# A change to a kernel

A Trainium2 kernel in Tile for eight cores. Each change is traced through the code before it is run; then its result is given, and at the end why.

## The inputs

From the reference program:

~~~python
D_MODEL = 1024
BATCH = 1
SEQ = 512
DEPTH = 1
D_MIX = D_MODEL
POOL_WIDTH = D_MIX // 4
POOL_WINDOWS = (2, 4, 8, 16)
POOL_GROUP = POOL_WIDTH // len(POOL_WINDOWS)
ATT_WIDTH = D_MIX - POOL_WIDTH
HEAD_DIM = 64
N_ATT_HEADS = ATT_WIDTH // HEAD_DIM
DILATED_GROUPS = ((128, 1), (512, 4), (2048, 16))
ATT_BLOCK = 128
N_BUCKETS = 32
MAX_DISTANCE = 2048
N_EXPERTS = 32
TOP_K = 4
D_FF = D_MODEL
SWIGLU_LIMIT = 7.0
SWIGLU_ALPHA = 1.702
MOE_BLOCK = 128
RMS_EPS = 1e-5
NEG_INF = -1e30
kernel_name = 'hybrid_pool_dilated_attn_moe'
_drawn_inputs = setup_float32
def setup_float32(seed: int = 0) -> dict:
    key = jax.random.key(0)
    ks = jax.random.split(key, 16)
    f32 = jnp.float32
    n_in = POOL_WIDTH + 3 * ATT_WIDTH
    nrm = lambda k, shape, scale: jax.random.normal(k, shape, f32) * scale
    return {
        'x': jax.random.normal(ks[0], (BATCH, SEQ, D_MODEL), f32),
        'norm1_g': 1.0 + nrm(ks[1], (DEPTH, D_MODEL), 0.05),
        'w_in': nrm(ks[2], (DEPTH, D_MODEL, n_in), D_MODEL ** -0.5),
        'pool_w': nrm(ks[3], (DEPTH, len(POOL_WINDOWS), POOL_GROUP, POOL_GROUP), POOL_GROUP ** -0.5),
        'pool_scale': 1.0 + nrm(ks[4], (DEPTH, POOL_WIDTH), 0.1),
        'rel_bias': nrm(ks[5], (N_BUCKETS, N_ATT_HEADS), 0.5),
        'w_out': nrm(ks[6], (DEPTH, D_MIX, D_MODEL), D_MIX ** -0.5),
        'norm2_g': 1.0 + nrm(ks[7], (DEPTH, D_MODEL), 0.05),
        'router_w': nrm(ks[8], (DEPTH, D_MODEL, N_EXPERTS), D_MODEL ** -0.5),
        'router_b': nrm(ks[9], (DEPTH, N_EXPERTS), 0.01),
        'w_gate_up': nrm(ks[10], (DEPTH, N_EXPERTS, D_MODEL, 2 * D_FF), D_MODEL ** -0.5),
        'b_gate_up': nrm(ks[11], (DEPTH, N_EXPERTS, 2 * D_FF), 0.02),
        'w_down': nrm(ks[12], (DEPTH, N_EXPERTS, D_FF, D_MODEL), D_FF ** -0.5),
        'b_down': nrm(ks[13], (DEPTH, N_EXPERTS, D_MODEL), 0.02),
        'final_g': 1.0 + nrm(ks[14], (D_MODEL,), 0.05),
    }
def setup_float32(seed=0):
    import zlib
    import numpy as np
    out = dict(_drawn_inputs(seed))
    spreads = {}
    factors = {'b_gate_up': 5.538, 'b_down': 6.299}
    for name, (base, spread) in spreads.items():
        noise = np.random.default_rng([zlib.crc32(name.encode()), seed]).standard_normal(out[name].shape)
        drawn = base * np.exp(spread * noise) if base else spread * noise
        out[name] = __import__('jax').numpy.asarray(drawn.astype(out[name].dtype))
    for name, factor in factors.items():
        out[name] = (out[name] * factor).astype(out[name].dtype)
    return out
def setup_inputs():
    return {k: jnp.asarray(v).astype(jnp.bfloat16) for k, v in setup_float32(0).items()}
~~~

## The kernel

This version passes the check below.

~~~python
import math
from contextlib import ExitStack
import ml_dtypes
import numpy as np
import concourse.bass as bass
import concourse.tile as tile
from concourse import mybir
from concourse.kernels.custom_comms.operand import get_peer_info
from concourse.libnrt import ArmIdentity
BF = mybir.dt.bfloat16
F32 = mybir.dt.float32
HF = mybir.dt.float16
ALU = mybir.AluOpType
ACT = mybir.ActivationFunctionType
AX = mybir.AxisListType
G8 = [list(range(8))]
CORES = ("core_a", "core_b", "hbm")
CAP = 96
EPS = 1e-5
NEG = -30000.0
WBUFS = 13
DEPTH = 4
N0, N1 = 18, 21
BUCKET_STARTS = [*range(16), 16, 22, 30, 40, 54, 73, 99, 134, 182, 246, 332, 450]
def input_shard_spec():
    return {
        "w_gate_up": (None, CORES, None, None),
        "b_gate_up": (None, CORES, None),
        "w_down": (None, CORES, None, None),
    }
def _bf(a):
    return np.asarray(a, np.float32).astype(ml_dtypes.bfloat16)
def _bias_rows():
    m = np.zeros((34, 640), np.float32)
    for j in range(639):
        delta = 511 - j
        if delta < 0:
            m[32, j] = NEG
            continue
        bucket = max(b for b, s in enumerate(BUCKET_STARTS) if s <= delta)
        m[bucket, j] = 1.0
        mult = (delta <= 128) + (delta % 4 == 0) + (delta % 16 == 0)
        if mult == 0:
            m[32, j] = NEG
        else:
            hi = float(_bf(math.log(mult)))
            m[32, j] = hi
            m[33, j] = math.log(mult) - hi
    return _bf(m)
def _pool_bands():
    out = np.zeros((8, 128, 3, 128), np.float32)
    for c in range(8):
        w = (2, 4, 8, 16)[c // 2]
        for s in range(128):
            for t in range(128):
                if 0 <= t - s < w:
                    out[c, s, 0, t] = 1.0 / min(t + 1, w)
                    out[c, s, 1, t] = 1.0 / w
                if t == s:
                    out[c, s, 0, t] -= 1.0
                    out[c, s, 1, t] -= 1.0
                if t + 128 - s < w:
                    out[c, s, 2, t] = 1.0 / w
    return _bf(out)
def _const_bf():
    eye = np.eye(128, dtype=np.float32)
    return _bf(np.concatenate([eye, eye[::-1]], axis=1))
def kernel(tc, ins, outs):
    with ExitStack() as es:
        _Kernel(tc, ins, outs, es).run()
class _Kernel:
    def __init__(self, tc, ins, outs, es):
        self.tc, self.nc, self.ins, self.out = tc, tc.nc, ins, outs[0]
        self.pool = es.enter_context(tc.sbuf_pool(name="main", bufs=1))
        self.wp = es.enter_context(tc.sbuf_pool(name="wts", bufs=1))
        self.psp = es.enter_context(tc.psum_pool(name="ps", bufs=1))
        self.drp = es.enter_context(tc.tile_pool(name="dr", bufs=1, space=bass.MemoryType.DRAM))
    def T(self, shape, dt, name, **kw):
        return self.pool.tile(shape, dt, name=name, **kw)
    def PS(self, dt=F32, last=False):
        return self.psp.tile([128, 512 if dt == F32 else 1024], dt, tag="pl" if last else "ps", bufs=1 if last else 7, name="ps")
    def run(self):
        with self.tc.manual_schedule(engines={mybir.EngineType.PE, mybir.EngineType.SP, mybir.EngineType.Pool}):
            self.body()
    def exchange(self, dst, src, **pattern):
        tc = self.tc
        with tc.collective(replica_groups=G8, shared_outs=[dst], sems=1) as cc:
            (s0,) = cc.sems
            inc = cc.remote_dma_broadcast_einops(dst, src, remote_sem=s0, **pattern)
            cc.wait_inc(s0, inc, acquire=[dst])
    def stream(self):
        ins = self.ins
        for i in range(16):
            e, j = divmod(i, 4)
            t = self.gu[e, j] = self.wp.tile([128, 8, 2, 256], BF, tag="w", bufs=WBUFS, name="gu")
            src = ins["w_gate_up"][0, e].rearrange("(k p) c -> p k c", p=128)
            for g in range(2):
                for kh in range(2):
                    yield self.wdma(t[:, 4 * kh:4 * kh + 4, g, :], src[:, 4 * kh:4 * kh + 4, g * 1024 + 256 * j:g * 1024 + 256 * j + 256])
        for i in range(8):
            q, e2 = divmod(i, 2)
            t = self.wp.tile([128, 2, 8, 256], BF, tag="w", bufs=WBUFS, name="wd")
            for ee in range(2):
                e = 2 * e2 + ee
                self.wd[q, e] = t[:, ee]
                src = ins["w_down"][0, e].rearrange("(f p) c -> p f c", p=128)
                for fh in range(2):
                    yield self.wdma(t[:, ee, 4 * fh:4 * fh + 4, :], src[:, 4 * fh:4 * fh + 4, q * 256:(q + 1) * 256])
    def weights(self, upto, after=None):
        while len(self.wq) < upto and next(self.wgen, None) is not None:
            if after is not None:
                self.dep(self.wq[-1], after.ins, "turn")
                after = None
    def dep(self, later, earlier, reason):
        self.tc.add_manual_dep(later, earlier.name, mybir.DependencyInfo(mybir.DependencyClass.Sync, mybir.DependencyReason.DATA), reason=reason)
    def wdma(self, dst, src):
        d = self.nc.sync.dma_start(out=dst, in_=src)
        if len(self.wq) >= DEPTH:
            self.dep(d.ins, self.wq[-DEPTH], "pace")
        self.wq.append(d.ins)
        return d
    def body(self):
        tc, nc, ins, out = self.tc, self.nc, self.ins, self.out
        T, PS = self.T, self.PS
        PE, DVE, SC, POOL, SP = nc.tensor, nc.vector, nc.scalar, nc.gpsimd, nc.sync
        self.gu, self.wd, self.wq, self.wgen = {}, {}, [], self.stream()
        SLOW = dict(allow_slow_non_contiguous=True)
        cbf_d = nc.inline_tensor(_const_bf(), name="cbf")
        oh_d = nc.inline_tensor(_bias_rows(), name="onehot")
        band_d = nc.inline_tensor(_pool_bands(), name="bands")
        def ids(eng):
            pid = eng.partition_id()
            grp = eng.snap(pid // 2)
            odd = eng.snap(pid % 2)
            return pid, grp, odd, eng.snap(grp * 3 + odd * 2), eng.snap(grp * 3 + 1)
        wz = T([128, 512], BF, "wz")
        DVE.memset(wz[:], 0.0)
        mhalf = T([128, 1], F32, "mhalf")
        POOL.memset(mhalf[:], -0.5)
        onesf = T([128, 128], F32, "onesf")
        POOL.memset(onesf[:], 1.0)
        lw = T([34, 2], BF, "lw")
        DVE.memset(lw[:], 1.0)
        ones = T([128, 128], BF, "ones")
        DVE.memset(ones[:], 1.0)
        cbf = T([128, 256], BF, "cbf_s")
        SC.dma_start(out=cbf[:], in_=cbf_d[:, :])
        rowsb = T([8, 128], BF, "rowsb")
        SC.dma_start(out=rowsb[0:8, :], in_=ins["norm1_g"][0].rearrange("(k p) -> k p", p=128))
        xall = T([128, 4, 1024], BF, "xall", tag="s2")
        for i in range(4):
            SP.dma_start(out=xall[:, i, :], in_=ins["x"][0, i * 128:(i + 1) * 128, :])
        ident, flip = cbf[:, 0:128], cbf[:, 128:256]
        wraw = T([128, 8, 416], BF, "wraw", tag="s4")
        win = ins["w_in"][0].rearrange("(k p) c -> p k c", p=128)
        pid, grp, odd, hA, hB = ids(SP)
        for o, src, n in ((0, hA * 64 + 256, 64), (64, hB * 64 + 256, 64), (128, hA * 64 + 1024, 64), (192, hB * 64 + 1024, 64),
                          (256, hA * 64 + 1792, 64)):
            SP.dma_start(out=wraw[:, :, o:o + n], in_=win[:, :, bass.ds(src, n)])
        ppid, pgrp, podd, pA, pB = ids(POOL)
        POOL.dma_start(out=lw[0:32, 0:1], in_=ins["rel_bias"][:, bass.ds(pA, 1)], **SLOW)
        POOL.dma_start(out=lw[0:32, 1:2], in_=ins["rel_bias"][:, bass.ds(pB, 1)], **SLOW)
        oh = T([34, 640], BF, "oh")
        POOL.dma_start(out=oh[:], in_=oh_d[:, :])
        identh = T([128, 128], HF, "identh")
        DVE.tensor_copy(identh[:], ident)
        identf = T([128, 128], F32, "identf")
        DVE.tensor_copy(identf[:], ident)
        pfill = PS(last=True)
        def fill(n, cols=512, bank=pfill):
            for _ in range(n):
                PE.matmul(bank[:, :cols], wz[:, 0:128], wz[:, :cols], start=True, stop=True)
        fill(6)
        g1c = T([128, 8], F32, "g1c")
        prow = PS(BF)
        pxT = [PS(BF) for _ in range(4)]
        ss = T([128, 4], F32, "ss")
        ms = T([128, 4], F32, "ms")
        rs = T([128, 4], F32, "rs1")
        diag = T([128, 4, 128], F32, "diag", tag="sgd")
        bline = self.drp.tile([2, 640], HF, name="bline")
        line = T([2, 640], HF, "line")
        for i in range(4):
            for k in range(8):
                PE.transpose(pxT[k // 2][:, (k % 2) * 512 + i * 128:(k % 2) * 512 + i * 128 + 128], xall[:, i, k * 128:(k + 1) * 128], ident)
            if i == 0:
                PE.transpose(prow[:, 0:8], rowsb[0:8, :], ident[0:8, 0:8])
                DVE.tensor_copy(g1c[:], prow[:, 0:8])
            junk = T([128, 1024], BF, "junk", bufs=2)
            if i == 2:
                DVE.scalar_tensor_tensor(junk[:], xall[:, i, :], 1.0, xall[:, i, :], op0=ALU.mult, op1=ALU.mult, accum_out=ss[:, i:i + 1])
            else:
                SC.activation(junk[:], xall[:, i, :], ACT.Square, accum_out=ss[:, i:i + 1])
            POOL.tensor_scalar(ms[:, i:i + 1], ss[:, i:i + 1], 1.0 / 1024.0, EPS, op0=ALU.mult, op1=ALU.add)
            POOL.tensor_tensor(rs[:, i:i + 1], ms[:, i:i + 1], mhalf[:], op=ALU.pow)
            POOL.tensor_scalar(diag[:, i, :], identf[:], rs[:, i:i + 1], None, op0=ALU.mult)
        for c0, n in ((0, 512), (512, 128)):
            ps = PS()
            PE.matmul(ps[0:2, :n], lw[:], oh[:, c0:c0 + n], start=True, stop=True)
            DVE.tensor_copy(line[:, c0:c0 + n], ps[0:2, :n])
        SP.dma_start(out=bline[:], in_=line[:])
        for o, src, n in ((320, hB * 64 + odd * 32 + 1792, 32), (352, grp * 64, 64)):
            SP.dma_start(out=wraw[:, :, o:o + n], in_=win[:, :, bass.ds(src, n)])
        self.weights(2)
        tab = T([128, 2, 512], HF, "tab")
        SP.dma_start(out=tab[:], in_=bass.AP(tensor=bline[:].tensor, offset=0, ap=[[1, 128], [640, 2], [1, 512]]))
        hT = T([128, 8, 512], HF, "hT", tag="s1")
        for k in range(8):
            pv = pxT[k // 2][:, (k % 2) * 512:(k % 2) * 512 + 512]
            if k % 2:
                SC.activation(hT[:, k, :], pv, ACT.Copy, scale=g1c[:, k:k + 1])
            else:
                DVE.tensor_scalar(hT[:, k, :], pv, g1c[:, k:k + 1], None, op0=ALU.mult)
        rows2 = T([72, 128], BF, "rows2")
        band = T([128, 3, 128], BF, "band")
        POOL.dma_start(out=band[:], in_=band_d[bass.ds(ppid, 1)].rearrange("a p b t -> p (a b) t"))
        plw = T([64, 32], BF, "plw")
        POOL.dma_start(out=plw[:], in_=ins["pool_w"][0][bass.ds(pgrp, 1), :, bass.ds(podd * 32, 32)].rearrange("a p d -> p (a d)"), **SLOW)
        pscb = T([128, 1], BF, "pscb")
        DVE.memset(pscb[:], 1.0)
        POOL.dma_start(out=pscb[96:128, :], in_=ins["pool_scale"][0, bass.ds(ppid * 32, 32)].rearrange("(p a) -> p a", a=1), **SLOW)
        psc = T([128, 1], F32, "psc")
        wo = T([128, 8, 1024], BF, "wo", tag="s3")
        wod = ins["w_out"][0]
        wo2 = wod[256:1024, :].rearrange("(p h c) n -> h c p n", p=4, h=3, c=64)
        wos = wo[:].rearrange("q (p o) n -> q p o n", o=2)
        SP.dma_start(out=wos[0:64, :, 0, :], in_=wo2[0])
        SP.dma_start(out=wos[0:64, :, 1, :], in_=wo2[2])
        SP.dma_start(out=wos[64:96, :, 0, :], in_=wo2[1, 0:32])
        SP.dma_start(out=wos[64:96, :, 1, :], in_=wo2[1, 32:64])
        SP.dma_start(out=wo[96:128, :, :], in_=wod[0:256, :].rearrange("(r c) n -> c r n", c=32))
        self.weights(N0)
        xo = T([128, 512], BF, "xo")
        g2b = T([128, 512], BF, "g2b")
        gfb = T([128, 512], BF, "gfb")
        gain = T([1, 2, 1024], BF, "gain", tag="s5")
        POOL.dma_start(out=gain[0:1, 0, :], in_=ins["norm2_g"][0:1, :])
        POOL.dma_start(out=gain[0:1, 1, :], in_=ins["final_g"][:].rearrange("(a c) -> a c", a=1))
        for h in range(2):
            hs = slice(64 * h, 64 * h + 64)
            cs = slice(512 * h, 512 * h + 512)
            POOL.dma_start(out=xo[hs, :], in_=ins["x"][0, bass.ds(ppid * 64, 64), cs])
        rw = T([128, 8, 32], BF, "rw")
        POOL.dma_start(out=rows2[64:72, :], in_=ins["norm2_g"][0].rearrange("(k p) -> k p", p=128))
        POOL.dma_start(out=rows2[0:64, :], in_=ins["b_gate_up"][0].rearrange("e (f p) -> (e f) p", p=128))
        POOL.dma_start(out=rw[:], in_=ins["router_w"][0].rearrange("(k p) e -> p k e", p=128))
        rb = T([128, 32], BF, "rb")
        POOL.dma_start(out=rb[:], in_=ins["router_b"][0].partition_broadcast(128))
        bdn = T([32, 1024], BF, "bdn")
        POOL.dma_start(out=bdn[:], in_=ins["b_down"][0])
        upper = T([128, CAP], BF, "upper", tag="j2")
        POOL.affine_select(out=upper[:], in_=ones[:, 0:CAP], compare_op=ALU.is_ge, fill=0.0, base=0, pattern=[[1, CAP]], channel_multiplier=-1)
        tri = T([64, 2, 64], BF, "tri")
        POOL.affine_select(out=tri[:], in_=ones[0:64, :].rearrange("p (a b) -> p a b", a=2), compare_op=ALU.is_gt, fill=0.0, base=0, pattern=[[0, 2], [1, 64]], channel_multiplier=-1)
        POOL.tensor_copy(psc[:], pscb[:])
        rec = T([128, 8, 64], HF, "rec")
        every = T([128, 8, 512], BF, "every", tag="s2")
        gall = T([128, 8, 4], BF, "gall")
        rall = T([128, 8, 1], F32, "rall")
        block = ExitStack()
        cc = block.enter_context(tc.collective(replica_groups=G8, shared_outs=[rec[:], every[:], gall[:], rall[:]], sems=4))
        qs = T([128, 512], BF, "qs")
        ks = T([128, 512], BF, "ks")
        psq, psk, prs = PS(), PS(), PS()
        fill(2)
        for k in range(8):
            PE.matmul(psq[:], wraw[:, k, 0:128], hT[:, k, :], start=k == 0, stop=k == 7)
            if k % 2:
                i = k // 2
                PE.matmul(prs[:, i * 128:(i + 1) * 128], onesf[:], diag[:, i, :], start=True, stop=True)
        rsb = T([128, 512], F32, "rsb", tag="hn", bufs=2)
        SC.copy(rsb[:], prs[:])
        for k in range(8):
            PE.matmul(psk[:], wraw[:, k, 128:256], hT[:, k, :], start=k == 0, stop=k == 7)
        DVE.scalar_tensor_tensor(qs[:], psq[:], 0.125, rsb[:], op0=ALU.mult, op1=ALU.mult)
        DVE.tensor_tensor(ks[:], psk[:], rsb[:], op=ALU.mult)
        mix = PS()
        items = [(i, h) for i in (3, 2, 1, 0) for h in range(2)]
        vu = T([128, 4, 160], HF, "vu")
        st = {}
        def scores(n):
            i, h = items[n]
            w = 128 * (i + 1)
            rows = slice(64 * h, 64 * h + 64)
            ps = PS()
            PE.matmul(ps[:, :w], qs[rows, i * 128:(i + 1) * 128], ks[rows, 0:w], start=True, stop=False)
            PE.matmul(ps[:, :w], flip, tab[:, h, 384 - 128 * i:512], start=False, stop=True)
            nm = T([128, 1], F32, "nm", bufs=4)
            DVE.tensor_reduce(nm[:], ps[:, :w], AX.X, ALU.max, negate=True)
            pr = T([128, 512], HF, "pr", bufs=4)
            ll = T([128, 1], F32, "ll", bufs=4)
            SC.activation(pr[:, :w], ps[:, :w], ACT.Exp, bias=nm[:], accum_out=ll[:])
            rl = T([128, 1], F32, "rl", bufs=4)
            DVE.reciprocal(rl[:], ll[:])
            DVE.tensor_scalar(pr[:, :w], pr[:, :w], rl[:], None, op0=ALU.mult)
            st[n] = pr
        def transposes(n):
            i, h = items[n]
            w = 128 * (i + 1)
            pr = st[n]
            pt = PS(HF)
            for j in range(i + 1):
                PE.transpose(pt[:, j * 128:(j + 1) * 128], pr[:, j * 128:(j + 1) * 128], identh[:])
            pts = T([128, 512], HF, "pts", bufs=3)
            (DVE.tensor_copy if h else SC.copy)(pts[:, :w], pt[:, :w])
            st[n] = pts
        def values(n):
            i, h = items[n]
            dv = slice(0, 64) if h == 0 else slice(64, 96)
            for j in range(i + 1):
                PE.matmul(mix[dv, i * 128:(i + 1) * 128], vu[:, j, dv], st[n][:, j * 128:(j + 1) * 128], start=j == 0, stop=j == i)
        mine = T([128, 8, 64], HF, "mine")
        mixv = mix[:].rearrange("p (s t) -> p s t", s=8)
        def evac(i):
            DVE.tensor_scalar(mine[:, 2 * i:2 * i + 2, :], mixv[:, 2 * i:2 * i + 2, :], psc[:], None, op0=ALU.mult)
        def vproj(ih):
            ps = PS()
            for ii in range(2):
                i = 2 * ih + ii
                for k in range(8):
                    PE.matmul(ps[:, ii * 160:ii * 160 + 160], hT[:, k, i * 128:(i + 1) * 128], wraw[:, k, 256:416], start=k == 0, stop=k == 7)
            DVE.tensor_tensor(vu[:, 2 * ih:2 * ih + 2, :], ps[:, 0:320].rearrange("p (a b) -> p a b", a=2),
                              rs[:, 2 * ih:2 * ih + 2].unsqueeze(2).to_broadcast([128, 2, 160]), op=ALU.mult)
        vproj(0)
        for n in range(2):
            scores(n)
        vproj(1)
        for n in range(2, 4):
            scores(n)
        psb = PS()
        for i in range(4):
            PE.matmul(psb[0:64, i * 128:(i + 1) * 128], vu[:, i, 96:160], band[:, 0 if i == 0 else 1, :], start=True, stop=i == 0)
            if i:
                PE.matmul(psb[0:64, i * 128:(i + 1) * 128], vu[:, i - 1, 96:160], band[:, 2, :], start=False, stop=True)
        pooled = T([64, 512], HF, "pooled")
        SC.copy(pooled[:], psb[0:64, :])
        for n in range(8):
            transposes(n)
            fill(2, 256)
            if n + 4 < 8:
                scores(n + 4)
            if n == 1:
                PE.matmul(mix[96:128, :], plw[:], pooled[:], start=True, stop=True, tile_position=(0, 96))
            if n:
                values(n - 1)
            if n in (2, 4, 6):
                evac(4 - n // 2)
        values(7)
        evac(0)
        fill(4)
        send0 = cc.remote_dma_broadcast_einops(rec[:], mine[:], remote_sem=cc.sems[0], rearrange="R P S F -> S P R F")
        cc.wait_inc(cc.sems[0], send0, acquire=[rec[:]])
        self.weights(N1, cc.last_trigger)
        pair = T([128, 2, 64], F32, "pair")
        POOL.tensor_tensor(pair[:, 0, :], identf[:, 0:64], identf[:, 64:128], op=ALU.add)
        POOL.tensor_scalar(pair[:, 0, :], pair[:, 0, :], 1.0 / 1024.0, None, op0=ALU.mult)
        POOL.tensor_copy(pair[:, 1, :], pair[:, 0, :])
        pairv = pair[:].rearrange("p a b -> p (a b)")
        iota = T([128, CAP], BF, "iota")
        pio = PS()
        PE.matmul(pio[:, 0:CAP], ones[0:CAP, :], upper[0:CAP, :], start=True, stop=True)
        SC.copy(iota[:], pio[:, 0:CAP])
        for n, to in enumerate((g2b, gfb)):
            pgb = PS()
            for h in range(2):
                PE.matmul(pgb[64 * h:64 * h + 64, :], ones[0:1, 0:64], gain[0:1, n, 512 * h:512 * h + 512], start=True, stop=True)
            (DVE.tensor_copy if n else SC.copy)(to[:], pgb[:])
        prow = PS(BF)
        PE.transpose(prow[:, 0:72], rows2[:], ident[0:72, 0:72])
        cols = T([128, 72], F32, "cols")
        SC.copy(cols[:], prow[:, 0:72])
        upb = T([128, 4, 8], F32, "upb")
        POOL.tensor_scalar(upb[:], cols[:, 0:64].rearrange("p (e g f) -> p e g f", g=2, f=8)[:, :, 1, :], 1.0, None, op0=ALU.add)
        rwg = T([128, 8, 32], F32, "rwg")
        POOL.tensor_tensor(rwg[:], rw[:], cols[:, 64:72].unsqueeze(2).to_broadcast([128, 8, 32]), op=ALU.mult)
        px = [PS(), PS()]
        for c in range(2):
            for r in range(8):
                for h in range(2):
                    PE.matmul(px[c][64 * h:64 * h + 64, 0:256], rec[:, r, :], wo[:, r, 512 * h + 256 * c:512 * h + 256 * c + 256], start=r == 0, stop=False)
            PE.matmul(px[c][:, 0:256], ident, xo[:, 256 * c:256 * c + 256], start=False, stop=True)
        x2 = T([128, 512], F32, "x2")
        junk2 = T([128, 512], BF, "junk2", tag="j2")
        def rstd_of(cols_, name):
            pp = PS()
            for n_, c_ in enumerate(cols_):
                PE.matmul(pp[:, 0:1], pairv, c_, start=n_ == 0, stop=n_ == len(cols_) - 1)
            s2 = T([128, 1], F32, name + "m")
            DVE.tensor_scalar(s2[:], pp[:, 0:1], EPS, None, op0=ALU.add)
            r_ = T([128, 1], F32, name + "r")
            POOL.tensor_tensor(r_[:], s2[:], mhalf[:], op=ALU.pow)
            return r_
        s1 = T([128, 2], F32, "n2s")
        x2g = T([128, 512], F32, "x2g", tag="junk", bufs=2)
        x2t = T([128, 512], F32, "x2t", tag="hn", bufs=2)
        pxt = [PS(), PS()]
        for c in range(2):
            cs = slice(256 * c, 256 * c + 256)
            SC.activation(junk2[:, cs], px[c][:, 0:256], ACT.Square, accum_out=s1[:, c:c + 1])
            DVE.tensor_copy(x2[:, cs], px[c][:, 0:256])
            DVE.tensor_tensor(x2g[:, cs], x2[:, cs], g2b[:, cs], op=ALU.mult)
        for n in range(2):
            PE.transpose(pxt[0][:, n * 128:(n + 1) * 128], x2[:, n * 128:(n + 1) * 128], identf[:])
        SC.copy(x2t[:, 0:256], pxt[0][:, 0:256])
        rstd2 = rstd_of([s1[:, 0:1], s1[:, 1:2]], "n2")
        h2 = T([128, 512], BF, "h2")
        DVE.tensor_scalar(h2[:, 0:256], x2g[:, 0:256], rstd2[:], None, op0=ALU.mult)
        SC.activation(h2[:, 256:512], x2g[:, 256:512], ACT.Copy, scale=rstd2[:])
        send1 = cc.remote_dma_broadcast_einops(every[:], h2[:], remote_sem=cc.sems[1], repeat="R p f -> S p R f")
        for n in range(2):
            PE.transpose(pxt[1][:, n * 128:(n + 1) * 128], x2[:, (2 + n) * 128:(3 + n) * 128], identf[:])
        SC.copy(x2t[:, 256:512], pxt[1][:, 0:256])
        plg = PS()
        for n, kk in enumerate((0, 1, 4, 5, 2, 3, 6, 7)):
            h, c = kk // 4, kk % 4
            for dup in range(2):
                PE.matmul(plg[64 * dup:64 * dup + 64, 0:32], x2t[:, c * 128 + 64 * h:c * 128 + 64 * h + 64], rwg[:, kk, :], start=n == 0, stop=n == 7)
        lg = T([128, 32], F32, "lg")
        DVE.scalar_tensor_tensor(lg[:], plg[:, 0:32], rstd2[:], rb[:], op0=ALU.mult, op1=ALU.add)
        v8 = T([128, 8], F32, "v8")
        DVE.max(v8[:], lg[:])
        nv = T([128, 1], F32, "nv")
        DVE.tensor_scalar(nv[:], v8[:, 0:1], -1.0, None, op0=ALU.mult)
        ex = T([128, 32], F32, "ex")
        SC.activation(ex[:], lg[:], ACT.Exp, bias=nv[:])
        em = T([128, 32], F32, "em")
        es_ = T([128, 1], F32, "es_")
        DVE.scalar_tensor_tensor(em[:], lg[:], v8[:, 3:4], ex[:], op0=ALU.is_ge, op1=ALU.mult, accum_out=es_[:])
        er = T([128, 1], F32, "er")
        DVE.reciprocal(er[:], es_[:])
        gates = T([128, 8, 4], BF, "gates")
        gates_made = DVE.tensor_scalar(gates[:], em[:].rearrange("p (s e) -> p s e", s=8), er[:], None, op0=ALU.mult)
        send2 = cc.remote_dma_broadcast_einops(gall[:], gates[:], remote_sem=cc.sems[2], rearrange="R P S F -> S P R F")
        cc.wait_inc(cc.sems[1], send1, acquire=[every[:]])
        cc.wait_inc(cc.sems[2], send2, acquire=[gall[:]])
        x2b = T([128, 512], F32, "x2b", tag="junk", bufs=2)
        fill(5)
        pgt = PS(BF)
        PE.transpose(pgt[0:32, 0:128], gates[:].rearrange("p s e -> p (s e)"), ident)
        gtt = T([32, 128], BF, "gtt")
        SC.copy(gtt[:], pgt[0:32, 0:128])
        pbd = PS()
        for h in range(2):
            PE.matmul(pbd[64 * h:64 * h + 64, :], gtt[:, 0:64], bdn[:, 512 * h:512 * h + 512], start=True, stop=True)
        DVE.tensor_tensor(x2b[:], pbd[:], x2[:], op=ALU.add)
        fill(3)
        msk = T([128, 8, 4], BF, "msk")
        DVE.tensor_scalar(msk[:], gall[:], 0.0, None, op0=ALU.is_gt)
        ppos = PS()
        PE.matmul(ppos[:, 0:32], tri[:].rearrange("p a b -> p (a b)"), msk[0:64].rearrange("p r e -> p (r e)"), start=True, stop=False)
        for r in range(7):
            PE.matmul(ppos[:, 4 * (r + 1):32], ones[0:64, :], msk[0:64, r:r + 1, :].to_broadcast([64, 7 - r, 4]), start=False, stop=r == 6)
        fill(3)
        posm = T([128, 8, 4], BF, "posm")
        self.weights(4 * WBUFS, gates_made)
        DVE.scalar_tensor_tensor(posm[:].rearrange("p r e -> p (r e)"), ppos[:, 0:32], 1.0, msk[:].rearrange("p r e -> p (r e)"), op0=ALU.add, op1=ALU.mult)
        def onehot(pos):
            P = T([128, 8, 4, CAP], BF, "P", tag="s4")
            for r, n in ((0, 1), (1, 1), (2, 2), (4, 2), (6, 2)):
                DVE.tensor_tensor(P[:, r:r + n].rearrange("p r e s -> p (r e) s"), iota[:].unsqueeze(1).to_broadcast([128, 4 * n, CAP]),
                                  pos[:, r:r + n, :].rearrange("p r e -> p (r e)").unsqueeze(2).to_broadcast([128, 4 * n, CAP]), op=ALU.is_equal)
            return P
        def gather(P):
            XT = T([128, 8, 4 * CAP], BF, "XT", tag="s1")
            for cc2 in range(2):
                pg = {(c, h): PS(last=cc2 == 1 and c + h == 4) for c in (2 * cc2, 2 * cc2 + 1) for h in range(2)}
                for r in range(8):
                    for c in (2 * cc2, 2 * cc2 + 1):
                        for h in range(2):
                            hs = slice(64 * h, 64 * h + 64)
                            PE.matmul(pg[c, h][:, 0:4 * CAP], every[hs, r, c * 128:(c + 1) * 128], P[hs, r].rearrange("p e s -> p (e s)"), start=r == 0, stop=r == 7)
                for lo, hi in ((0, CAP), (CAP, 4 * CAP)) if cc2 else ((0, 4 * CAP),):
                    for c, h in pg:
                        (SC.copy if h else DVE.tensor_copy)(XT[:, 4 * h + c, lo:hi], pg[c, h][:, lo:hi])
            return XT
        P = onehot(posm)
        XT = gather(P)
        posr = T([128, 8, 4], F32, "posr")
        DVE.scalar_tensor_tensor(posr[:].rearrange("p r e -> p (r e)"), ppos[:, 0:32], 1.0, msk[:].rearrange("p r e -> p (r e)"), op0=ALU.add, op1=ALU.mult)
        rounds = T([128, 1], F32, "rounds")
        top = T([128, 1], F32, "top")
        roundi = T([128, 1], mybir.dt.int32, "roundi")
        def count_rounds():
            pc = PS()
            PE.matmul(pc[:, 0:32], ones[0:64, :], msk[0:64].rearrange("p r e -> p (r e)"), start=True, stop=True)
            cnt = T([128, 4], F32, "cnt")
            DVE.tensor_reduce(cnt[:], pc[:, 0:32].rearrange("p (r e) -> p e r", r=8), AX.X, ALU.add)
            DVE.tensor_reduce(top[:], cnt[:], AX.X, ALU.max)
            DVE.tensor_scalar(rounds[:], top[:], float(CAP), None, op0=ALU.is_gt)
            for n in range(2, -(-512 // CAP)):
                DVE.scalar_tensor_tensor(rounds[:], top[:], float(n * CAP), rounds[:], op0=ALU.is_gt, op1=ALU.add)
            send3 = cc.remote_dma_broadcast_einops(rall[:], rounds[:], remote_sem=cc.sems[3], repeat="R p f -> S p R f")
            cc.wait_inc(cc.sems[3], send3, acquire=[rall[:]])
            block.close()
            DVE.tensor_reduce(top[:], rall[:].rearrange("p r f -> p (r f)"), AX.X, ALU.max)
            DVE.tensor_copy(roundi[:], top[:])
        def transposed(pv, gv, to, psl, col, pts=None):
            pts = pts or [PS(BF), PS(BF)]
            for r in range(8):
                hs = slice(64 * (r % 2), 64 * (r % 2) + 64)
                PE.transpose(pts[r % 2][0:CAP, (r // 2) * 64:(r // 2) * 64 + 64], pv(hs, r), ident[hs, hs])
            for r in range(8):
                hs = slice(64 * (r % 2), 64 * (r % 2) + 64)
                PE.matmul(psl[r % 2][0:CAP, col:col + 1], pv(hs, r), gv(hs, r), start=r < 2, stop=r >= 6)
            tv = to.rearrange("p (a b t) -> p b a t", b=2, t=64)
            for b in range(2):
                (SC.copy if b else DVE.tensor_copy)(tv[:, b], pts[b][0:CAP, 0:256].rearrange("p (a t) -> p a t", a=4))
        def slot_gates(to, psl, n):
            DVE.tensor_copy(to, psl[0][0:CAP, 0:n])
            DVE.tensor_tensor(to, to, psl[1][0:CAP, 0:n], op=ALU.add)
        def onehots(ee):
            if ee == 0:
                psl.extend((PS(last=True), PS()))
            transposed(lambda hs, r: P[hs, r, ee, :], lambda hs, r: gall[hs, r, ee:ee + 1], gat[0:CAP, ee, :], psl, ee)
            if ee == 3:
                slot_gates(gsl[0:CAP, :], psl, 4)
        gat = T([128, 4, 512], BF, "gat", tag="s5")
        gsl = T([128, 4], F32, "gsl")
        def gate_up(xt, gu, gbias, ubias, gs, us):
            for g in range(2):
                pgu = PS()
                for ff in range(2):
                    for k in range(8):
                        PE.matmul(pgu[:, ff * CAP:(ff + 1) * CAP], gu[:, k, g, ff * 128:(ff + 1) * 128], xt(k), start=k == 0, stop=k == 7)
                pv = pgu[:, 0:2 * CAP].rearrange("p (f s) -> p f s", f=2)
                if g == 0:
                    DVE.tensor_tensor(gs, pv, gbias.unsqueeze(2).to_broadcast([128, 2, CAP]), op=ALU.add)
                else:
                    for ff in range(2):
                        SC.activation(us[:, ff, :], pv[:, ff, :], ACT.Identity, bias=ubias[:, ff:ff + 1])
        def swiglu(gs, us, name):
            DVE.tensor_scalar(gs[:], gs[:], 7.0, None, op0=ALU.min)
            sg = T([128, 8, CAP], BF, "sg", tag="sgd")
            SC.activation(sg[:], gs[:], ACT.Sigmoid, scale=1.702)
            DVE.tensor_tensor(sg[:], sg[:], gs[:], op=ALU.mult)
            DVE.tensor_scalar(us[:], us[:], 8.0, -6.0, op0=ALU.min, op1=ALU.max)
            a = T([128, 8, CAP], BF, name)
            DVE.tensor_tensor(a[:], us[:], sg[:], op=ALU.mult)
            return a
        def preact():
            return T([128, 8, CAP], BF, "gs", bufs=2), T([128, 8, CAP], BF, "us", bufs=2)
        act = []
        psl = []
        more = []
        def after(e, j):
            if e == 1:
                onehots(j)
            if e == 2 and j == 0:
                count_rounds()
            if e == 3 and j == 1:
                more.append(nc.values_load(roundi[0:1, 0:1], min_val=0, max_val=-(-512 // CAP) - 1, skip_runtime_bounds_check_because="a count of thresholds passed"))
            self.weights(4 * WBUFS + 16 * e + 4 * (j + 1))
        for e in range(4):
            gs, us = preact()
            for j in range(4):
                fs = slice(2 * j, 2 * j + 2)
                gate_up(lambda k: XT[:, k, e * CAP:(e + 1) * CAP], self.gu[e, j], cols[:, e * 16 + 2 * j:e * 16 + 2 * j + 2], upb[:, e, fs], gs[:, fs, :], us[:, fs, :])
                after(e, j)
            act.append(swiglu(gs, us, f"act{e}"))
        self.weights(96)
        x3 = T([128, 512], F32, "x3", tag="hn", bufs=2)
        s3 = T([128, 3], F32, "n3s")
        POOL.memset(s3[:, 2:3], 0.0)
        xg = T([128, 512], BF, "xg", tag="hn", bufs=2)
        px3 = None
        rs = T([128, 8, 8, 2, 64], BF, "rs", tag="s3")
        snd = [rs[:, q] for q in range(4)]
        rcv = [rs[:, 4 + q] for q in range(4)]
        sums = {}
        def presum(q, src):
            sums[q] = T([128, 2, 64], BF, "sm", bufs=2)
            half = T([128, 4, 128], F32, "half", tag="junk", bufs=2)
            rv = src.rearrange("p r k t -> p r (k t)")
            POOL.tensor_tensor(half[:], rv[:, 0:4, :], rv[:, 4:8, :], op=ALU.add)
            POOL.tensor_tensor(half[:, 0:2, :], half[:, 0:2, :], half[:, 2:4, :], op=ALU.add)
            POOL.tensor_tensor(sums[q][:].rearrange("p k t -> p (k t)"), half[:, 0, :], half[:, 1, :], op=ALU.add)
        def reduce(q):
            h, a = divmod(q, 2)
            hs = slice(64 * h, 64 * h + 64)
            cs = slice(256 * a, 256 * a + 256)
            if q < 3:
                sm = sums[q]
                for kk in range(2):
                    PE.matmul(px3[hs, 256 * a + 128 * kk:256 * a + 128 * kk + 128], sm[:, kk, :], ident, start=True, stop=True)
                DVE.tensor_tensor(x3[hs, cs], px3[hs, cs], x2b[hs, cs], op=ALU.add)
                (DVE if q == 2 else POOL).tensor_tensor(xg[hs, cs], x3[hs, cs], gfb[hs, cs], op=ALU.mult)
                SC.activation(junk2[hs, cs], x3[hs, cs], ACT.Square, accum_out=s3[hs, a:a + 1])
            else:
                for kk in range(2):
                    ks = slice(256 + 128 * kk, 384 + 128 * kk)
                    for r in range(8):
                        PE.matmul(last[kk][hs, 256:384], rcv[q][:, r, kk, :], ident, start=False, stop=r == 7)
                    SC.activation(junk2[hs, ks], last[kk][hs, 256:384], ACT.Square, accum_out=s3[hs, 1 + kk:2 + kk])
                    DVE.tensor_tensor(xg[hs, ks], last[kk][hs, 256:384], gfb[hs, ks], op=ALU.mult)
        def down(a, wt, gate, on_dve, py=None):
            py = py or PS()
            for f in range(8):
                PE.matmul(py[0:CAP, 0:256], a[:, f, :], wt[:, f, :], start=f == 0, stop=f == 7)
            yg = T([128, 256], BF, "yg", bufs=3)
            if on_dve:
                DVE.tensor_scalar(yg[0:CAP, :], py[0:CAP, 0:256], gate, None, op0=ALU.mult)
            else:
                SC.activation(yg[0:CAP, :], py[0:CAP, 0:256], ACT.Copy, scale=gate)
            return yg
        def combine(e, yg, po):
            for kk in range(2):
                PE.matmul(po[kk][:], yg[0:CAP, kk * 128:(kk + 1) * 128], gat[0:CAP, e, :], start=e == 0, stop=e == 3)
        def tokens(bank):
            return bank[:].rearrange("p (s t) -> p s t", s=8)
        def finish(q, e, yg, po):
            combine(e, yg, po)
            if e == 3:
                DVE.tensor_copy(snd[q][:, :, 0, :], tokens(po[0]))
                SC.copy(snd[q][:, :, 1, :], tokens(po[1]))
                self.exchange(rcv[q], snd[q], rearrange="R P S a b -> S P R a b")
        pend = None
        for q in range(4):
            po = [PS(), PS()]
            for e in range(4):
                yg = down(act[e], self.wd[q, e], gsl[0:CAP, e:e + 1], e % 2)
                if pend:
                    finish(*pend)
                pend = (q, e, yg, po)
                if q and e == 3:
                    presum(q - 1, rcv[q - 1])
                if q == 2 and e == 1:
                    px3 = PS(last=True)
                if q >= 2 and e == 1:
                    reduce(q - 2)
        last = [PS(), PS()]
        for kk in range(2):
            PE.matmul(last[kk][64:128, 256:384], identf[64:128, 64:128], x2b[64:128, 256 + 128 * kk:384 + 128 * kk], start=True, stop=False)
        finish(*pend)
        reduce(2)
        banks = [PS() for _ in range(4)]
        both = PS(BF)
        with tc.If(more[0] > 0):
            for q in range(4):
                POOL.memset(snd[q], 0.0)
            with tc.For_i(0, more[0]):
                DVE.tensor_scalar(posr[:], posr[:], -float(CAP), None, op0=ALU.add)
                with tc.For_i(0, 4) as e:
                    pe = T([128, 8], F32, "pe")
                    DVE.tensor_copy(pe[:].unsqueeze(2), posr[:, :, bass.ds(e, 1)])
                    ge = T([128, 8], BF, "ge")
                    DVE.tensor_copy(ge[:].unsqueeze(2), gall[:, :, bass.ds(e, 1)])
                    gub = T([128, 2, 8], F32, "gub")
                    DVE.tensor_copy(gub[:, 0, :], cols[:, bass.ds(e * 16, 8)])
                    DVE.tensor_copy(gub[:, 1:2, :], upb[:, bass.ds(e, 1), :])
                    gub = gub[:].rearrange("p g f -> p (g f)")
                    Pe = T([128, 8, CAP], BF, "Pe", tag="s4")
                    DVE.tensor_tensor(Pe[:], iota[:].unsqueeze(1).to_broadcast([128, 8, CAP]), pe[:].unsqueeze(2).to_broadcast([128, 8, CAP]), op=ALU.is_equal)
                    Xe = T([128, 8, CAP], BF, "Xe", tag="s1")
                    with tc.For_i(0, 4) as c:
                        ec = T([128, 8, 128], BF, "ec", tag="sgd")
                        DVE.tensor_copy(ec[:], every[:, :, bass.ds(c * 128, 128)])
                        pg = banks[0:2]
                        for r in range(8):
                            for h in range(2):
                                hs = slice(64 * h, 64 * h + 64)
                                PE.matmul(pg[h][:, 0:CAP], ec[hs, r, :], Pe[hs, r, :], start=r == 0, stop=r == 7)
                        for h in range(2):
                            (SC.copy if h else DVE.tensor_copy)(Xe[:, bass.ds(c + 4 * h, 1), :], pg[h][:, 0:CAP].unsqueeze(1))
                    pslx = banks[2:4]
                    ovx = T([128, 512 + 16 * CAP], BF, "ovx", tag="s5")
                    gate = ovx[:, 0:512]
                    gslx = T([128, 1], F32, "gslx")
                    transposed(lambda hs, r: Pe[hs, r, :], lambda hs, r: ge[hs, r:r + 1], gate[0:CAP, :], pslx, 0, [both[:, 0:512], both[:, 512:1024]])
                    slot_gates(gslx[0:CAP, :], pslx, 1)
                    gux = ovx[:, 512:512 + 16 * CAP].rearrange("p (f s) -> p f s", s=CAP)
                    with tc.For_i(0, 16) as j:
                        t = self.wp.tile([128, 2, 8, 256], BF, tag="w", bufs=WBUFS, name="gux")
                        SP.dma_start(out=t[:, 0, :, 0:128], in_=ins["w_gate_up"][0, bass.ds(e, 1), :, bass.ds(j * 128, 128)].rearrange("a (k p) c -> p (a k) c", p=128))
                        pgu = banks[3]
                        for k in range(8):
                            PE.matmul(pgu[:, 0:CAP], t[:, 0, k, 0:128], Xe[:, k, :], start=k == 0, stop=k == 7)
                        DVE.tensor_tensor(gux[:, bass.ds(j, 1), :], pgu[:, 0:CAP].unsqueeze(1), gub[:, bass.ds(j, 1)].unsqueeze(2).to_broadcast([128, 1, CAP]), op=ALU.add)
                    ax = swiglu(gux[:, 0:8, :], gux[:, 8:16, :], "act0")
                    with tc.For_i(0, 4) as q:
                        t = self.wp.tile([128, 2, 8, 256], BF, tag="w", bufs=WBUFS, name="wd")
                        SP.dma_start(out=t[:, 0], in_=ins["w_down"][0, bass.ds(e, 1), :, bass.ds(q * 256, 256)].rearrange("a (f p) c -> p (a f) c", p=128))
                        yg = down(ax, t[:, 0], gslx[0:CAP, :], True, banks[2])
                        po = banks[0:2]
                        for kk in range(2):
                            PE.matmul(po[kk][:], yg[0:CAP, kk * 128:(kk + 1) * 128], gate[0:CAP, :], start=True, stop=True)
                            sv = rs[:, bass.ds(q, 1), :, kk, :].rearrange("p a s t -> p (a s) t")
                            DVE.tensor_tensor(sv, sv, tokens(po[kk]), op=ALU.add)
            for q in range(4):
                h, a = divmod(q, 2)
                hs, cs = slice(64 * h, 64 * h + 64), slice(256 * a, 256 * a + 256)
                self.exchange(rcv[0], snd[q], rearrange="R P S a b -> S P R a b")
                presum(q, rcv[0])
                for kk in range(2):
                    px = last[kk][hs, 256:384] if q == 3 else banks[q][hs, 128 * kk:128 * kk + 128]
                    PE.matmul(px, sums[q][:, kk, :], ident, start=q < 3, stop=q < 3)
                if q < 3:
                    DVE.tensor_tensor(x3[hs, cs], x3[hs, cs], banks[q][hs, 0:256], op=ALU.add)
                    POOL.tensor_tensor(xg[hs, cs], x3[hs, cs], gfb[hs, cs], op=ALU.mult)
                    SC.activation(junk2[hs, cs], x3[hs, cs], ACT.Square, accum_out=s3[hs, a:a + 1])
        fin = T([128, 4, 1024], BF, "fin", tag="s2")
        res = T([128, 4, 1024], BF, "res", tag="s1")
        rall3 = T([128, 4], F32, "rall3")
        oview = out[0].rearrange("(a p) c -> p a c", p=128)
        pa_of = {a.logical: a.pa for a in (ArmIdentity(k, n=128) for k in range(128))}
        ENG = mybir.EngineType
        def sender(arm):
            rank = arm.logical % 8
            peer = get_peer_info(arm.pa, pa_of[arm.logical - rank])
            rows = slice(64 * (rank % 2), 64 * (rank % 2) + 64)
            return rows, rank // 2, int(rank > 3), dict(pid=peer.peer_pid, routing_id=peer.peer_routing_id, dma_engine_mask=peer.peer_dma_mask)
        with tc.collective(replica_groups=G8, shared_outs=[fin[:], rall3[:]], sems=4) as cc:
            reduce(3)
            for arm in tc.SwitchCoreId([ENG.Pool], n=128):
                if arm.logical % 8:
                    rows, a, far, kw = sender(arm)
                    for h in range(2):
                        cc.remote_dma(fin[rows, a, 512 * h:512 * h + 512], xg[64 * h:64 * h + 64, :], remote_sem=cc.sems[far], **kw)
                else:
                    cc.wait_entry_barrier(synchronizes=[fin[:], rall3[:]])
            rstd3 = rstd_of([s3[:, n:n + 1] for n in range(3)], "n3")
            y = T([128, 512], BF, "y")
            for arm in tc.SwitchCoreId([ENG.Pool, ENG.SP, ENG.Activation, ENG.DVE], n=128):
                if arm.logical % 8:
                    rows, a, far, kw = sender(arm)
                    cc.remote_dma(rall3[rows, a:a + 1], rstd3[0:64, :], remote_sem=cc.sems[2 + far], **kw)
                else:
                    DVE.tensor_scalar(y[:], xg[:], rstd3[:], None, op0=ALU.mult)
                    for h in range(2):
                        (SC if h else SP).dma_start(out=out[0, 0:64, 512 * h:512 * h + 512], in_=y[64 * h:64 * h + 64, :])
                    for far, parts in ((0, ((slice(64, 128), 0), (slice(0, 128), 1))), (1, ((slice(0, 128), 2), (slice(0, 128), 3)))):
                        ranks = range(4, 8) if far else range(1, 4)
                        n = sum(bin(get_peer_info(pa_of[arm.logical + r], arm.pa).peer_dma_mask).count("1") for r in ranks)
                        acq = [(fin[ps, a, :], rall3[ps, a:a + 1]) for ps, a in parts]
                        cc.wait_inc(cc.sems[far], 2 * n, acquire=[f for f, _ in acq])
                        cc.wait_inc(cc.sems[2 + far], n, acquire=[r for _, r in acq])
                        for ps, a in parts:
                            DVE.tensor_scalar(res[ps, a, :], fin[ps, a, :], rall3[ps, a:a + 1], None, op0=ALU.mult)
                            (SC if a % 2 else SP).dma_start(out=oview[ps, a], in_=res[ps, a, :])
~~~

## The check

Each version is built for the chip and then run in the instruction-level simulator with its race detector on. The run must end, and the outputs must be finite and agree with the reference within bounds. A version can fail by a data race, a semaphore race, a deadlock, NaN or inf, wrong values, a read of memory that it has not written, or a refusal by the build. The simulator fills memory that was never written with NaN and refuses most reads of bytes that still belong to an earlier tile. Tile gives a tile its slot at its first write; tiles of one tag take their slots in the order in which the code first writes them, while other ready work may be reordered; a deadlock over slots is found when the kernel is built.

## Change 1, to the kernel above

~~~diff
--- before.py
+++ after.py
@@ -15,7 +15,7 @@
 AX = mybir.AxisListType
 G8 = [list(range(8))]
 CORES = ("core_a", "core_b", "hbm")
-CAP = 96
+CAP = 64
 EPS = 1e-5
 NEG = -30000.0
 WBUFS = 13
~~~

### Trace

1. The diff has one hunk: `CAP = 96` becomes `CAP = 64`. It alters `upper`, `iota`, `P`, `XT`, `gs`/`us`, `sg`, `act*`, `Pe`, `Xe` and `ovx`, the partition ranges `0:CAP`, the PSUM column ranges, the threshold loop in `count_rounds` and `max_val`. No tag, semaphore or buffer count changes.

2. Space: every CAP-sized tile shrinks. `P` goes from 6144 to 4096 bytes in `s4`, where `wraw` (6656) sets the slot. `XT` goes from 6144 to 4096 in `s1`, where `hT` sets 8192. `ovx` is (512+1024)*2 = 3072 in `s5`, under `gat` at 4096. No space is lost.

3. Is `iota` still 1..CAP? `PE.matmul(pio[:, 0:CAP], ones[0:CAP, :], upper[0:CAP, :]...)` sums rows p <= s over 64 rows. Column 0 gives 1 and column 63 gives 64. `upper` is written over all 128 partitions first. Closed.

4. Gather: `4 * CAP` = 256 columns, or 1024 bytes in one bank. The split evacuation covers (0,64) and (64,256). `gate_up` reads `XT[:, k, e * CAP:(e + 1) * CAP]`, with 192:256 for e=3, all written. Closed.

5. Operands: `P[hs, r, ee, :]` is now 64 stationary columns, so outputs occupy partitions 0-63. `gat`, `gsl` and `yg` are both written and read only in `0:CAP`. `combine` contracts over 64 initialised rows starting at 0. In the main path, row halves 0 and 64 go to separate banks through `pts[r % 2]` and `psl[r % 2]`. Closed.

6. Does capacity now overflow? 512 tokens times 4 choices over 32 experts averages exactly 64. Unless all experts tie at 64, some count exceeds 64, so `rounds` is at least 1 somewhere. The max over `rall` gives every core the same branch. At 96, about four binomial deviations (7.5) above the mean, the branch was probably not taken. The riskiest effect is therefore that the `tc.If` body now runs.

7. Bounds: `range(2, 8)` tests 128..448, and 512 tokens gives 7. `max_val` is 8-1 = 7. Closed.

8. Values: `posr` holds (pos+1)*mask in F32. After one subtraction, position 65 becomes 1 and masked entries become -64, which never match. In the main pass, position 65 matches no iota entry, so that token is neither duplicated nor lost. bf16 `posm` is exact up to 256. An unmatched expert produces zero gates and adds zero.

9. Trips in the fallback: j=0 uses `gub` column 0 and weight columns 0:128. j=8 uses up bias 0 and columns 1024:1152. j=15 ends at 2048. c=3 writes `Xe` indices 3 and 7. q=3 writes `rs[:, 3]`. The `ovx` upper part is filled over 16 trips before `swiglu`. All reads have writers.

10. Merge: `POOL.memset(snd[q], 0.0)` rewrites a buffer that an earlier exchange sent, and `rcv[0]` is reused four times. Each reuse opens its own `tc.collective` with `shared_outs=[dst]`. The internals of its entry barrier and of source release are not printed. For q<3 `x3` gets the extra sum, then `xg` and `s3` are redone. For q=3 the extra goes into `last` with `start=False`, ahead of `reduce(3)`, which reads the untouched `rcv[3]`. The arithmetic closes.

11. PSUM in the fallback: `[both[:, 0:512], both[:, 512:1024]]` lies in one 2 KiB bank. Transposes for even r read rows 0-63, and those for odd r read rows 64-127. Both write partitions 0-63 of that bank. The Trainium skill's PSUM page warns that different row tiles must not write one bank at once, and queue order alone does not cover this. The columns are disjoint and the transposes do not accumulate, so no value is corrupted by ordinary overwriting. Whether the detector treats in-order TensorE transposes as a conflict is not shown. This remains a real possibility of B.

12. The other fallback banks hold: `banks[0:2]` split `pg` by half and `pslx` uses `banks[2:4]`. Seven "ps" buffers carry 4 `banks`, `both` and 2 `last`. The structure is unchanged from the built version, so no new slot cycle appears.

13. Weighing: sizes, indices and the residual arithmetic close, and the fallback delivers the dropped tokens. The riskiest new access is the now-executed `both` transposes, whose disjoint column halves and in-order completion on TensorE protect the data; a bank-conflict report is the main remaining threat, followed by reuse of `snd`. The forecast leans to a pass, with a data race as the chief alternative.

Verdict before the run: it passes the check (chance of passing: 60 in 100).

### Result

The version failed with a data race.

~~~text
concourse.bass_interp.WorkerRaceCondition: Worker process crashed during simulation: 1 (exit code 1), 2 (exit code 1), 3 (exit code 1), 4 (exit code 1), 5 (exit code 1), 6 (exit code 1), 7 (exit code 1), 8 (exit code 1)
Worker 1 raised bass_rust.PsumBankConflict: PSUM bank conflict (core 0): PE WRITE(ps_1934) and the earlier PE WRITE(ps_1934) both use PSUM bank 2, partitions 0-31, and nothing orders them: the earlier instruction is PE instruction #2246 and engine PE is only synchronized with PE instructions through #2244. PSUM collision: two Tensor Engine matmuls from different row tiles (stationary operands at SBUF partitions 0 and 64, tiling mode 64x64) write the same PSUM bank quadrant (partitions 0-63 and 0-63) without ordering. The PE array runs different row tiles of one tiling mode concurrently; on trn [cut]
Prior Instruction I-2009 :  PE Matmult out=[dt.bfloat16@ps_1934_set:[[1024, 64], [1, 64]]] in=[dt.bfloat16@cbf_s_117_set:[[256, 64], [1, 64]], dt.bfloat16@Pe_1972_set:[[512, 64], [1, 64]]] start_tensor_calc=True stop_tensor_calc=True is_transpose=True tile_size=(64, 64) tile_position=(0, 0) ldweights=False  layer=timed_kernel
Current Instruction I-2010 :  PE Matmult out=[dt.bfloat16@ps_1934_set+512:[[1024, 64], [1, 64]]] in=[dt.bfloat16@cbf_s_117_set+16448:[[256, 64], [1, 64]], dt.bfloat16@Pe_1972_set+32832:[[512, 64], [1, 64]]] start_tensor_calc=True stop_tensor_calc=True is_transpose=True tile_size=(64, 64) tile_position=(64, 0) ldweights=False  layer=timed_kernel
Prior Instruction Traceback:
File "kernel.py", line 70, in kernel
_Kernel(tc, ins, outs, es).run()
File "kernel.py", line 84, in run
self.body()
File "kernel.py", line 668, in body
transposed(lambda hs, r: Pe[hs, r, :], lambda hs, r: ge[hs, r:r + 1], gate[0:CAP, :], pslx, 0, [both[:, 0:512], bo
~~~

## Trying a fix

Step 11 found this: I-2009 and I-2010, row tiles 0 and 64, both write `ps_1934`, which is `both`, in bank 2, unordered. Each row half needs its own bank. All seven "ps" banks are taken; the "pl" bank is free once `reduce(2)` has read `px3`.

~~~diff
--- before.py
+++ after.py
@@ -634,5 +634,5 @@
         reduce(2)
         banks = [PS() for _ in range(4)]
-        both = PS(BF)
+        both = [PS(BF), PS(BF, last=True)]
         with tc.If(more[0] > 0):
             for q in range(4):
@@ -666,5 +666,5 @@
                     gate = ovx[:, 0:512]
                     gslx = T([128, 1], F32, "gslx")
-                    transposed(lambda hs, r: Pe[hs, r, :], lambda hs, r: ge[hs, r:r + 1], gate[0:CAP, :], pslx, 0, [both[:, 0:512], both[:, 512:1024]])
+                    transposed(lambda hs, r: Pe[hs, r, :], lambda hs, r: ge[hs, r:r + 1], gate[0:CAP, :], pslx, 0, both)
                     slot_gates(gslx[0:CAP, :], pslx, 1)
                     gux = ovx[:, 512:512 + 16 * CAP].rearrange("p (f s) -> p f s", s=CAP)
~~~

Even and odd `r` now transpose into different banks, as the main path already does. PSUM holds seven "ps" tiles plus one "pl" tile, eight banks; `px3` has its last reader before the `tc.If`, so the slot comes free. The gate matmuls and `pg` already split by half. The remaining risk is a second fault further on in the fallback, which has only now begun to run: the reuse of `snd` and `rcv[0]`, or the merge into `last`. Chance of passing: 77 in 100.

The patched version passed the check.

The run confirms that separate banks remove the reported conflict and that no further fault stopped this check; the patched version was not run on a chip. The patch cures the fault and keeps `CAP = 64`. It adds no wait of its own between the two row tiles, and gives up only the "pl" bank, which had no later user. The main path's `transposed` calls already use two banks, so no other printed call needs mending.

## Why change 1 failed

The rule stands in the Trainium skill's PSUM page: TensorE writes from different row tiles of one tiling mode must not meet in one bank and quadrant, and queue order does not separate them. Disjoint columns do not help.

The same call stands in the passing kernel. What protected it is likely that no expert exceeded 96 tokens, so the branch was not taken; no printed run shows the counts. A chip is at risk too: for matmuls the page measured error 1004 at four or more fp32 columns.

The trace in hindsight. Step 13 went wrong. It relied on "disjoint column halves and in-order completion on TensorE protect the data". Step 11 had found the exact pair and cited the warning that queue order is not enough, but then left the detector's behaviour open. With step 6's near-certain branch and no wait between r=0 and r=1, the fault was near certain too.

The main path already gave the answer: `pts = pts or [PS(BF), PS(BF)]` uses two banks, as step 5 noticed.

The other suspect, the reuse of `snd` and `rcv[0]` in step 10, was left as it stood, and the patched version passes; no fault was shown there.

To carry over. When a changed constant makes a rarely taken branch run, check its code as new. In any code, keep TensorE writes from different row tiles of one tiling mode out of the same PSUM bank and quadrant, or order them with a wait or an explicit drain, since neither disjoint columns nor queue order keeps them apart.
